# A change to a kernel

A Trainium2 kernel in raw Bass. Each change is traced through the code before it is run; then its result is given, and at the end why.

## The inputs

From the reference program:

~~~python
D_MODEL = 1024
BATCH = 1
SEQ = 256
DEPTH = 2
GRID_W = 64
CTX_LEN = 256
N_MIXERS = 4
BLOCK = 128
WINDOW = 128
WIN_HEADS = 16
WIN_KV = 4
WIN_HD = 64
AX_HEADS = 8
AX_KV = 2
AX_HD = 128
ML_HEADS = 4
ML_DK = 128
ML_DV = 256
ML_CHUNK = 128
D_FF = 2816
ROPE_THETA = 10000.0
EPS = 1e-6
NEG = -1e30
DEPTH_2 = 1
HEAD_DIM = 64
N_NSA_HEADS = 8
N_NSA_KV = 2
NSA_GROUP = N_NSA_HEADS // N_NSA_KV
N_FOX_HEADS = 8
D_NSA = N_NSA_HEADS * HEAD_DIM
D_FOX = N_FOX_HEADS * HEAD_DIM
D_MIX = D_NSA + D_FOX
D_KV = N_NSA_KV * HEAD_DIM
D_PROJ = D_NSA + 6 * D_KV + 3 * N_NSA_HEADS + 3 * D_FOX + N_FOX_HEADS
CMP_BLOCK = 32
CMP_STRIDE = 16
CMP_HIDDEN = 128
SEL_BLOCK = 64
SEL_TOPK = 16
WINDOW_2 = 512
Q_BLOCK = 128
N_EXPERTS = 32
TOP_K = 4
D_FF_2 = D_MODEL
SWIGLU_LIMIT = 7.0
SWIGLU_ALPHA = 1.702
PLE_DIM = 256
NEG_2 = -1e30
FORCED_SCORE = 1e9
_drawn_inputs = setup_inputs
def setup_inputs(seed=0):
    out = dict(first_inputs(seed))
    for name, value in second_inputs(seed + 1).items():
        if name != "x":
            out[name + "_2"] = value
    return out
def setup_inputs(seed=0):
    import zlib
    import numpy as np
    out = dict(_drawn_inputs(seed))
    spreads = {}
    factors = {'win_q_norm': 4.206,
     'win_k_norm': 3.993,
     'win_sink': 8.0,
     'pe_cmp_k_2': 3.532,
     'b_router_2': 3.022,
     'b_up_2': 8.0,
     'b_down_2': 8.0,
     'ln_ple_2': 150.082,
     'ln_f_2': 22.85}
    for name, (base, spread) in spreads.items():
        noise = np.random.default_rng([zlib.crc32(name.encode()), seed]).standard_normal(out[name].shape)
        drawn = base * np.exp(spread * noise) if base else spread * noise
        out[name] = jnp.asarray(drawn.astype(out[name].dtype))
    for name, factor in factors.items():
        out[name] = (out[name] * factor).astype(out[name].dtype)
    return out
~~~

## The kernel

This version passes the check below. Parts that the changes do not touch are left out, as marked.

~~~python
from contextlib import ExitStack
import numpy as np
import concourse.bass as bass
from concourse import mybir
F32 = mybir.dt.float32
F32R = mybir.dt.float32r
I32 = mybir.dt.int32
ALU = mybir.AluOpType
ACT = mybir.ActivationFunctionType
AX_X = mybir.AxisListType.X
P = 128
D = 1024
KC = D // P
T = 256
TT = 2 * T
# ... lines 16 to 63 left out
DENSE = dict(ada=48, qkv=6, win_out=4, up0=22, down0=11, sc_in=12, sc_out=4,
# ... lines 65 to 70 left out
ATT_GROUPS = {0: 4, 2: 5, 3: 6, 5: 7, 6: 8}
NORM_GROUPS = {1: 9, 2: 10, 3: 11}
ADA_BANK = [6 if g in NORM_GROUPS.values() else 7 for g in range(GROUPS)]
RUNS = [("ada", 0, 8), ("qkv", 2, 2), ("ada", 8, 4), ("qkv", 4, 2), ("qkv", 0, 2), ("ada", 12, 24), ("win_out", 0, 4), ("ada", 36, 4), ("up0", 0, 22),
        ("down0", 0, 11), ("ada", 40, 4), ("sc_in", 0, 12), ("sc_out", 0, 4), ("ada", 44, 4), ("up1", 0, 22), ("down1", 0, 11),
        ("w_in", 0, 11), ("cmp", 0, 2), ("w_out", 0, 4), ("moe", 0, CELLS), ("gate", 0, 4)]
def plan_weights():
# ... lines 78 to 85 left out
    for name, base, items in RUNS:
        if name in ("moe", "gate"):
            at = 0
        at += at % 2 if name == "ada" else 0
# ... lines 90 to 121 left out
def build(nc, wdense, wmoe, small_d, tab_d, tab2_d, x_d, ctx_d, p_d, wg_d, wr_d, bup_d, bdown_d, out_d):
    with ExitStack() as stack:
# ... lines 124 to 129 left out
        hT = sb("hT", [P, KC, TT])
        aT_ = sb("aT", [P, KC * TT])
        aT_at = nc.sbuf_base - KC * TT * 4
# ... lines 133 to 135 left out
        sq = sb("sq", [P, 2, TT])
        rstd = sb("rstd", [P, TT])
# ... lines 138 to 148 left out
        ps = stack.enter_context(nc.psum_tensor("ps", [P, 8, 512], F32))
# ... lines 150 to 175 left out
        ff_hi = placed("ff_hi", A_at, FC * TT)[:].rearrange("p (c t) -> p c t", c=FC)[:, :, 0:T]
        ff_lo = placed("ff_lo", A_at, FC * TT)[:].rearrange("p (c t) -> p c t", c=FC)[:, :, T:TT]
# ... lines 178 to 204 left out
        qall = A[:, 0:2048].rearrange("p (c t) -> p c t", c=8)
        kn = A[:, 4096:5120].rearrange("p (c t) -> p c t", c=2)
        kd = A[:, 5120:7168]
# ... lines 208 to 216 left out
        ff = A[:, 0:FC * TT].rearrange("p (c t) -> p c t", c=FC)
# ... lines 218 to 224 left out
        v_proj, v_ready, kd_ready = sem("v_proj"), sem("v_ready"), sem("kd_ready")
        att_s, att_l, att_nm = sem("att_s"), sem("att_l"), sem("att_nm")
# ... lines 227 to 244 left out
        def used(name, k):
            if name == "ada":
# ... lines 247 to 285 left out
        L2_spare = [[hT[:, 2, T + P * h:T + P * h + P], hT[:, h, T:TT]] for h in range(2)]
# ... lines 287 to 292 left out
        cmp_bias, cmp_L, cmp_PT = hT[:, 6, T:TT], hT[:, 7, T:TT], hT[:, 5, T:TT]
        cmp_v = hT[:, 3:5, T:TT]
# ... lines 295 to 407 left out
        def _(sp):
# ... lines 409 to 420 left out
            for name, base, items in RUNS[:RUNS.index(("w_in", 0, 11))]:
                run(name, base, items)
                if (name, base) == ("qkv", 2):
                    sp.dma_start(hT[:, :, T:TT], ctx_d).then_inc(ctx_in, 16)
# ... lines 425 to 437 left out
            sp.dma_start(hT[:, :, T:TT], wdense[PLAN["w_ple"]["source"]].rearrange("p (k n) -> p k n", k=KC)).then_inc(p_in, 16)
# ... lines 439 to 486 left out
        def _(pool):
            def dup_keys():
                for t in range(2):
                    pool.wait_ge(qk_rope, 24 + 3 * (t + 1))
                    pool.wait_ge(k_scaled, t + 1)
                    for g in range(2 * t, 2 * t + 2):
                        for half in range(2):
                            pool.tensor_copy(kd[64 * half:64 * half + 64, g * TT:(g + 1) * TT],
                                             kn[64 * (g % 2):64 * (g % 2) + 64, t, :]).then_inc(kd_ready, 1)
            def ffn(L):
                for j in range(FC):
                    pool.wait_ge(*ffn_at(L, "silu", j + 1))
                    pool.wait_ge(*ffn_at(L, "shift", j * 4 + 4))
                    pool.tensor_tensor(ff[:, j, T:TT], ffn_buf(2, j % 2), ffn_buf(1, j % 2), ALU.mult).then_inc(ffn_sem["act"], 1)
# ... lines 501 to 522 left out
            def slope_times_distance():
                pool.wait_ge(tab2_in, 16)
                for c in range(4):
                    if c >= 2:
                        pool.wait_ge(b_l, 2 * (3 * (c - 2) + 1) + 2)
                    for h in range(2):
                        head = 2 * c + h
                        pool.tensor_tensor(slopes[c % 2][:, h, :], table2("dist"), table2("slope", head, head + 1).broadcast_to([P, TT]),
# ... lines 531 to 542 left out
        def _(act):
# ... lines 544 to 591 left out
            def window_qkv():
                def ctx_square(c):
                    if c >= 4:
                        act.wait_ge(ctx_sum, c - 3)
                    act.activation(sq4[:, c % 4, :], hT[:, c, T:TT], ACT.Square).then_inc(ctx_sq, 1)
# ... lines 597 to 600 left out
                def query(t):
# ... lines 602 to 605 left out
                    act.activation(qall[:, t, :], qk_bank(t)[:, 0:T], ACT.Copy, scale=qg[:]).then_inc(q_gained, 1)
# ... lines 607 to 612 left out
                def ctx_root_():
                    act.wait_ge(ctx_sum, 8)
                    act.activation(rstd[:, T:TT], ps[:, 6, 0:T], ACT.Sqrt, bias=eps[:, 0:1]).then_inc(ctx_root, 1)
# ... lines 616 to 644 left out
                for k in range(4):
                    act.wait_ge(v_proj, 2 * (k // 2) + 2)
                    act.activation(vall[:, k, :], ps[:, 6 + k // 2, (k % 2) * 256:(k % 2 + 1) * 256], ACT.Copy).then_inc(v_ready, 1)
            def win_attention():
# ... lines 649 to 670 left out
                for c in range(10):
# ... lines 672 to 677 left out
                    if c - 1 in ATT_GROUPS:
                        ada_copy(ATT_GROUPS[c - 1])
# ... lines 680 to 682 left out
            def ffn(L):
                up, down = f"up{L}", f"down{L}"
                def rounded(j):
                    act.wait_ge(*ffn_at(L, "act", j + 1))
                    act.activation(ff_hi[:, j], ff[:, j, T:TT], ACT.Copy).then_inc(ffn_sem["act_hi"], 1)
# ... lines 688 to 728 left out
            def block2_in():
                for f in range(16):
# ... lines 731 to 738 left out
                    elif f < 4:
                        for g in range(2):
                            for half in range(2):
                                act.activation(kd2[64 * half:64 * half + 64, g, f - 2, :], src[64 * g:64 * g + 64, :],
# ... lines 743 to 812 left out
            def norm_out():
                act.wait_ge(norm_sum, 8 * 5 + 8)
                act.activation(rstd[:, T:TT], ps[:, 0, T:TT], ACT.Sqrt, bias=eps[:, 0:1], scale=2.0).then_inc(norm_root, 1)
# ... lines 816 to 888 left out
            def ple():
# ... lines 890 to 900 left out
                act.activation(rstd[:, 0:T], ps[:, 3, T:TT], ACT.Sqrt, bias=eps[:, 0:1]).then_inc(norm_root, 1)
# ... lines 902 to 945 left out
        def _(dve):
# ... lines 947 to 970 left out
            def invert(n):
                cols = slice(0, NORMS[n]["T"] * NORMS[n]["groups"])
                dve.wait_ge(norm_root, n + 1)
                dve.reciprocal(rstd[:, cols], rstd[:, cols]).then_inc(norm_inv, 1)
            def norm(n, src=None, first=None):
# ... lines 976 to 990 left out
                        dve.tensor_tensor(lo, aL[:, c, :], hi, ALU.subtract).then_inc(norm_lo, 1)
                if n == 5:
                    dve.wait_ge(root_taken, 1)
                    dve.reciprocal(rstd[:, 0:T], rstd[:, 0:T]).then_inc(nsa_inv, 1)
                    dve.wait_ge(nsa_inv, 1)
                elif n > 0:
                    invert(n)
                if n != 5:
                    dve.wait_ge(norm_inv, n + 1)
                for c in range(KC + 1):
                    if n == 5 and c == 3:
                        dve.wait_ge(norm_root, n + 1)
                        dve.reciprocal(rstd[:, T:TT], rstd[:, T:TT]).then_inc(norm_inv, 1)
                    if n == 5 and c == 4:
                        dve.wait_ge(norm_inv, n + 1)
                    if c < KC:
                        scale(c)
                    if c == 0 and first:
                        split_item(*first)
                    if c >= 1 and x["split"]:
                        split(c - 1)
            def window_qkv():
                def rope(t):
                    dst = qall[:, t, :] if t < 8 else kn[:, t - 8, 0:T]
                    b = t % 2
                    dve.wait_ge(qk_rot, t + 1)
                    if t >= 2:
                        dve.wait_ge(qk_rope, 3 * (t - 1))
                    dve.tensor_tensor(rope_tmp[:, b, :], ps[:, 4, 0:T], table("sin"), ALU.mult).then_inc(qk_rope, 1)
                    dve.tensor_tensor(dst, dst, table("cos"), ALU.mult).then_inc(qk_rope, 1)
                    dve.wait_ge(qk_rope, 3 * t + 2)
                    dve.tensor_tensor(dst, dst, rope_tmp[:, b, :], ALU.add).then_inc(qk_rope, 1)
                def ctx_scale(*chunks):
                    for c in chunks:
                        dve.scalar_tensor_tensor(out=ctx_f[:, c, :], in0=hT[:, c, T:TT], scalar=ag[:, 0, c, 1:2], in1=rstd[:, T:TT],
                                                 op0=ALU.mult, op1=ALU.mult).then_inc(ctx_scaled, 1)
                def ctx_rest(*chunks):
                    for c in chunks:
                        dve.wait_ge(ctx_rounded, c + 1)
                        dve.scalar_tensor_tensor(out=ctx_lo[:, c, :], in0=ctx_f[:, c, :], scalar=mod[:, c, 1:2], in1=ctx_hi[:, c, :].bitcast(F32),
                                                 op0=ALU.add, op1=ALU.subtract).then_inc(ctx_split, 1)
                def key(j):
                    dve.wait_ge(k_root, j + 1)
                    dve.reciprocal(rt[:, j, :], rt[:, j, :]).then_inc(k_inv, 1)
                    dve.wait_ge(k_inv, j + 1)
                    dve.scalar_tensor_tensor(out=kn[:, j, :], in0=qk_bank(8 + j), scalar=vec("k_gain"), in1=rt[:, j, :],
                                             op0=ALU.mult, op1=ALU.mult).then_inc(k_scaled, 1)
                dve.wait_ge(consts_in, 48)
                split_item("qkv", QKV_ORDER[2])
                rope(0)
                rope(1)
                rope(2)
                modulation(QKV_GROUPS[3])
                split_item("qkv", QKV_ORDER[3])
                rope(3)
                dve.wait_ge(ctx_root, 1)
                dve.reciprocal(rstd[:, T:TT], rstd[:, T:TT]).then_inc(ctx_inv, 1)
                rope(4)
                dve.wait_ge(ctx_inv, 1)
                ctx_scale(0, 1, 2)
                split_item("qkv", QKV_ORDER[4])
                rope(5)
                ctx_scale(3, 4, 5)
                ctx_rest(0, 1, 2)
                modulation(QKV_GROUPS[6])
                rope(6)
                ctx_scale(6, 7)
                ctx_rest(3, 4, 5)
                split_item("qkv", QKV_ORDER[5])
                rope(7)
                ctx_rest(6, 7)
                dve.wait_ge(q_root, 1)
                dve.reciprocal(rq, q_rt).then_inc(q_inv, 1)
                dve.tensor_scalar(nsink, vec("sink"), -1.0, None, ALU.mult).then_inc(q_inv, 1)
                dve.wait_ge(q_inv, 1)
                dve.tensor_scalar(nrq, rq, -1.0, None, ALU.mult).then_inc(q_inv, 1)
                key(0)
                key(1)
                rope(8)
                rope(9)
# ... lines 1071 to 1077 stand in the diff
                        dve.wait_ge(kd_ready, 8)
# ... lines 1079 to 1084 stand in the diff
                        for s in range(2):
                            at = 4 * c + 2 * s + b
                            ins = dve.tensor_scalar(st[:, 4 + 2 * b + s:5 + 2 * b + s], st[:, 2 * b + s:2 * b + s + 1], nrq[:, at:at + 1],
                                                    nsink[:, 2 * c + b:2 * c + b + 1], ALU.mult, ALU.min)
                        ins.then_inc(att_nm, 1)
                def sums(c):
                    st = stats[:, 32 * (c % 2):32 * (c % 2) + 32]
                    dve.wait_ge(att_e, 6 * c + 6)
                    dve.tensor_tensor(st[:, 16:20], st[:, 8:12], st[:, 12:16], ALU.add).then_inc(att_inv, 1)
                    dve.wait_ge(att_inv, 2 * c + 1)
                    dve.reciprocal(st[:, 20:24], st[:, 16:20]).then_inc(att_inv, 1)
                    dve.wait_ge(att_inv, 2 * c + 2)
                    for b in range(2):
                        for s in range(2):
                            L = winL(c, b)[:, s, :]
                            dve.tensor_scalar(L, L, st[:, 20 + 2 * b + s:21 + 2 * b + s], None, ALU.mult).then_inc(att_p, 1)
                def rest(c):
                    dve.wait_ge(norm_hi, NORMS[0]["split1"] + c + 1)
                    dve.tensor_tensor(aL_lo[:, c, :], ps[:, 6, 0:T], aL_hi[:, c, :].bitcast(F32), ALU.subtract).then_inc(norm_lo, 1)
                dve.wait_ge(q_inv, 3)
                for c in range(9):
                    if c < 8:
                        scores(c)
                    if c >= 1:
                        sums(c - 1)
                    if c >= 2:
                        rest(c - 2)
                    if c - 2 in ATT_GROUPS:
                        modulation(ATT_GROUPS[c - 2])
                split_item("win_out", 0)
                rest(7)
                split_item("win_out", 1)
            def residual(signal, Tn, gate, splits, first=0):
                for n in range(KC):
                    if n in splits:
                        split_item(*splits[n])
                    dve.wait_ge(signal, first + n + 1)
                    for s in range(Tn // T):
                        dst = hT[:, n, s * T:(s + 1) * T]
                        y = ps[:, n, s * T:(s + 1) * T]
                        dve.scalar_tensor_tensor(out=dst, in0=y, scalar=mod[:, gate + n, s:s + 1], in1=dst,
                                                 op0=ALU.mult, op1=ALU.add).then_inc(h_updated, 1)
            def first_two(n, name):
                norm(n)
                split_item(name, 1)
                modulation(NORM_GROUPS[n])
            def ffn(L, after):
                up, down = f"up{L}", f"down{L}"
                def rest(j):
                    dve.wait_ge(*ffn_at(L, "act_hi", j + 1))
                    dve.tensor_tensor(ff_lo[:, j], ff[:, j, T:TT], ff_hi[:, j].bitcast(F32), ALU.subtract).then_inc(ffn_sem["act_lo"], 1)
                split_item(up, 2)
                for j in range(FC):
                    b = j % 2
                    for s in range(2):
                        y, c = ffn_bank(j, s), ffn_buf(s, b)
                        dve.wait_ge(*ffn_at(L, "center", j * 2 + s + 1))
                        dve.scalar_tensor_tensor(out=c[:, 1:T], in0=y[:, 0:T - 1], scalar=conv(L, 0, s)[:, j:j + 1], in1=c[:, 1:T],
                                                 op0=ALU.mult, op1=ALU.add).then_inc(ffn_sem["shift"], 1)
                        dve.wait_ge(*ffn_at(L, "shift", j * 4 + 2 * s + 1))
                        dve.scalar_tensor_tensor(out=c[:, 0:T - 1], in0=y[:, 1:T], scalar=conv(L, 2, s)[:, j:j + 1], in1=c[:, 0:T - 1],
                                                 op0=ALU.mult, op1=ALU.add).then_inc(ffn_sem["shift"], 1)
                    if 0 < j < FC - 2:
                        split_item(up, j + 2)
                    if j >= FC - 2:
                        split_item(down, j + 2 - FC)
                    if j >= 1:
                        rest(j - 1)
                rest(FC - 1)
                for k in range(2, 11):
                    split_item(down, k)
                dve.wait_ge(mod_ready, modulated(NORM_GROUPS[2 * L + 1]))
                residual(ffn_sem["down"], T, 48 * L + 40, {4: (after, 0)}, KC * L)
            def short_conv():
                def rest(n):
                    dve.wait_ge(norm_hi, NORMS[2]["split1"] + n + 1)
                    dve.tensor_tensor(sc_lo[:, n, :], A[:, n * T:(n + 1) * T], sc_hi[:, n, :].bitcast(F32), ALU.subtract).then_inc(norm_lo, 1)
                for n in range(KC):
                    b = n % 2
                    for k in sc_due(n):
# ... lines 1165 to 1423 left out
            def experts(M, n_route=None):
# ... lines 1425 to 1455 left out
                rows(slice(0, 1))
# ... lines 1457 to 1527 left out
            dve.wait_ge(mod_ready, modulated(max(ATT_GROUPS.values())))
# ... lines 1529 to 1555 left out
        def _(pe):
# ... lines 1557 to 1562 left out
            def split_tile(out, name, k, half, a_hi, a_lo, signal=None):
                n, b, cols = split_count(name, k), split_buf(name, k), slice(half * P, half * P + P)
# ... lines 1565 to 1573 left out
            def first_tiles(outs, name, items, signal, turn=None):
                x = NORMS[dict(qkv=0, up0=1, sc_in=2, up1=3, w_in=4, w_out=5, gate=6)[name]]
                tiles = [(outs[2 * i + half], k, split_buf(name, k), slice(half * P, half * P + P))
                         for i, k in enumerate(items) for half in range(2)]
# ... lines 1578 to 1591 left out
            def split_tokens(outs, name, k, a_hi, a_lo, signal, first=0):
# ... lines 1593 to 1595 left out
                for s, out in enumerate(outs):
                    for c in range(KC):
                        tokens = slice((first + s) * P, (first + s + 1) * P)
# ... lines 1599 to 1602 left out
            def ada(g, between=lambda: None):
                if g:
                    pe.wait_ge(mod_ready, modulated(g - 1))
                for a in range(2):
                    pair = PLAN["ada"]["first"][GROUP * g + 2 * a:GROUP * g + 2 * a + 2]
                    for x in pair:
                        pe.wait_ge(landed[x["cell"]], x["landed"])
                    c = pair[0]["cell"]
                    w = ring[:, c * CELL:(c + 2) * CELL].rearrange("p (q k n) -> p k q n", q=2, k=KC)
                    for k in range(2):
                        for t in range(4):
                            mm = pe.matmul(ps[32 * t:32 * t + 32, ADA_BANK[g], :], conds[:, 2 * t + k, 2 - 2 * a:34 - 2 * a], w[:, 2 * t + k],
                                           start=(a == 0 and k == 0), stop=(a == 1 and k == 1))
                        if a == 0 and k == 0:
                            between()
                    mm.then_inc(ada_out, 1)
# ... lines 1619 to 1624 left out
            def first_groups():
                pe.wait_ge(conds_ready, 2)
                first_sums()
                for g in range(FIRST_GROUPS):
                    ada(g)
# ... lines 1630 to 1634 left out
            def norm(n):
# ... lines 1636 to 1641 left out
                if n in NORM_GROUPS:
                    pe.wait_ge(h_updated, NORMS[n]["ready"] - 1)
                    ada(NORM_GROUPS[n], sums)
                else:
                    sums()
            def window_qkv():
                heads = table("head_mean")[:, 0:P:HD]
                def query_sums(t):
                    pe.wait_ge(qk_sq, t + 1)
                    for s in range(2):
                        mm = pe.matmul(ps[:, 2, 4 * t + 2 * s:4 * t + 2 * s + 2], q_sq[:, t % 2, s * P:(s + 1) * P], heads, start=True, stop=True)
                    mm.then_inc(qk_ss, 1)
                def key_sums(j):
                    pe.wait_ge(qk_sq, 9 + j)
                    if j == 1:
                        pe.wait_ge(q_gained, 8)
                    pe.matmul(ps[:, (3, 1)[j], :], table("head_mean"), sq[:, j, :], start=True, stop=True).then_inc(qk_ss, 1)
                def rotate(t):
                    src = qall[:, t, :] if t < 8 else kn[:, t - 8, 0:T]
                    if t < 8:
                        pe.wait_ge(q_gained, t + 1)
                    else:
                        pe.wait_ge(k_scaled, t - 7)
                    if t >= 1:
                        pe.wait_ge(qk_rope, 3 * (t - 1) + 1)
                    pe.matmul(ps[:, 4, 0:T], table("rot"), src, start=True, stop=True).then_inc(qk_rot, 1)
                def ctx_sums(*chunks):
                    for c in chunks:
                        pe.wait_ge(ctx_sq, c + 1)
                        pe.matmul(ps[:, 6, 0:T], table("mean"), sq4[:, c % 4, :], start=(c == 0), stop=(c == KC - 1)).then_inc(ctx_sum, 1)
                def key_half(j, s):
                    bank = qk_bank(8 + j)[:, s * T:(s + 1) * T]
                    if s == 0:
                        split_tile(bank, "qkv", 0, j, aL_hi, aL_lo)
                    else:
                        pe.wait_ge(ctx_split, KC)
                        split_tile(bank, "qkv", 0, j, ctx_hi, ctx_lo, qk_proj)
                def values(s):
                    hi, lo = (aL_hi, aL_lo) if s < 2 else (ctx_hi, ctx_lo)
                    split_tokens([ps[:, 6 + s // 2, (s % 2) * 256:(s % 2) * 256 + 256]], "qkv", 1, hi, lo, v_proj, s % 2)
                def after(t):
                    query_sums(t)
                    rotate(t)
                def query(t):
                    pe.wait_ge(q_gained, {4: 1, 5: 2, 6: 3, 7: 5}[t])
                    split_tile(qk_bank(t)[:, 0:T], "qkv", 2 + t // 2, t % 2, aL_hi, aL_lo, qk_proj)
                first_tiles([qk_bank(t)[:, 0:T] for t in range(4)], "qkv", QKV_ORDER[:2], qk_proj)
                ada(QKV_GROUPS[3])
                after(0)
                query(4)
                ctx_sums(0, 1, 2, 3)
                after(1)
                after(2)
                ada_turn(QKV_GROUPS[3])
                query(5)
                after(3)
                after(4)
                ctx_sums(4, 5, 6, 7)
                query(6)
                after(5)
                ada(QKV_GROUPS[6])
                query(7)
                after(6)
                ada_turn(QKV_GROUPS[6])
                pe.wait_ge(q_gained, 7)
                key_half(0, 0)
                after(7)
                pe.wait_ge(q_gained, 8)
                key_half(1, 0)
                key_half(0, 1)
                key_half(1, 1)
                key_sums(0)
                pe.wait_ge(ctx_root, 1)
                values(0)
                key_sums(1)
                values(1)
                rotate(8)
                pe.wait_ge(mod_ready, modulated(max(QKV_GROUPS.values())))
                values(2)
                values(3)
                rotate(9)
# ... lines 1723 to 1736 stand in the diff
                            n = 4 * c + 2 * b + s
                            pe.wait_ge(att_p, n + 1)
                            if n >= 2:
                                pe.wait_ge(att_pt, n - 1)
                            for k in range(4):
                                mm = pe.transpose(ps[:, 4 + s, k * P:(k + 1) * P], winL(c, b)[:, s, k * P:(k + 1) * P], ident)
                            mm.then_inc(att_t, 1)
                def outputs(c):
                    g = c // 2
                    pe.wait_ge(att_pt, 4 * c + 4)
                    if c >= 1:
                        pe.wait_ge(norm_lo, NORMS[0]["split1"] + c)
                    for k in range(4):
                        for b in range(2):
                            mm = pe.matmul(ps[64 * b:64 * b + 64, 6, 0:T], vall[:, k, g * HD:(g + 1) * HD], winPT[b][:, k, :],
                                           start=(k == 0), stop=(k == 3))
                    mm.then_inc(att_o, 1)
                pe.wait_ge(qk_rope, 24)
# ... lines 1755 to 1760 stand in the diff
                    if c < 7:
# ... lines 1762 to 1775 stand in the diff
                for n in range(KC):
                    split_tile(ps[:, n, 0:T], name, n // 2, n % 2, hi, lo, signal)
                norm(after)
            def ffn(L):
                up, down = f"up{L}", f"down{L}"
                first_tiles([ps[:, t, 0:T] for t in range(4)], up, (0, 1), ffn_sem["up"], NORM_GROUPS[2 * L + 1])
                for j in range(2, FC):
                    if j >= 3:
                        pe.wait_ge(*ffn_at(L, "shift", 4 * (j - 2)))
                    for s in range(2):
                        split_tile(ffn_bank(j, s), up, j, s, aL_hi, aL_lo, ffn_sem["up"])
                pe.wait_ge(*ffn_at(L, "shift", 4 * (FC - 2)))
                pe.wait_ge(mod_ready, modulated(NORM_GROUPS[2 * L + 1]))
                for j in range(11):
                    b = split_buf(down, j)
                    hi, lo = (w[:, b].rearrange("p k n -> p (k n)").rearrange("p (k n) -> p k n", k=2) for w in (wd_hi, wd_lo))
                    pe.wait_ge(split_hi, split_count(down, j))
                    if j < 10:
                        for group in ((2, 3, 6, 7), (4, 5, 0, 1)) if j == 0 else (range(KC),):
                            for k in range(2):
                                kk = 2 * j + k
                                pe.wait_ge(*ffn_at(L, "act_lo", kk + 1))
                                for n in group:
                                    if kk == 0 and n in (4, 0):
                                        pe.wait_ge(*ffn_at(L, "shift", 4 * (FC - 1 if n else FC)))
                                    pe.matmul(ps[:, n, 0:T], hi[:, k, n * P:(n + 1) * P], ff_hi[:, kk], start=(kk == 0), stop=False)
                                    pe.matmul(ps[:, n, 0:T], hi[:, k, n * P:(n + 1) * P], ff_lo[:, kk], start=False, stop=False)
                        pe.wait_ge(split_lo, split_count(down, j))
                        for n in range(KC):
                            for k in range(2):
                                mm = pe.matmul(ps[:, n, 0:T], lo[:, k, n * P:(n + 1) * P], ff_hi[:, 2 * j + k], start=False, stop=False)
                        mm.then_inc(ffn_sem["fed"], 1)
                    else:
                        pe.wait_ge(*ffn_at(L, "act_lo", FC))
                        pe.wait_ge(split_lo, split_count(down, j))
                        for n in range(KC):
                            for k in range(2):
                                kk, cols = 2 * j + k, slice(n * P, (n + 1) * P)
                                pe.matmul(ps[:, n, 0:T], hi[:, k, cols], ff_hi[:, kk], start=False, stop=False)
                                pe.matmul(ps[:, n, 0:T], hi[:, k, cols], ff_lo[:, kk], start=False, stop=False)
                                mm = pe.matmul(ps[:, n, 0:T], lo[:, k, cols], ff_hi[:, kk], start=False, stop=(k == 1))
                            mm.then_inc(ffn_sem["down"], 1)
                norm(2 * L + 2)
            def short_conv():
                first_tiles([ps[:, t, 0:T] for t in range(4)], "sc_in", (0, 1), sc_proj, NORM_GROUPS[2])
                for n in range(4, 24):
                    m, kind = n // 3, n % 3
                    if m >= 2 and kind == 0:
                        pe.wait_ge(sc_mix, m - 1)
                    split_tile(ps[:, 3 * (m % 2) + kind, 0:T], "sc_in", n // 2, n % 2, aL_hi, aL_lo, sc_proj)
                pe.wait_ge(sc_mix, KC)
                pe.wait_ge(mod_ready, modulated(NORM_GROUPS[2]))
                project("sc_out", sc_hi, sc_lo, NORMS[2]["split1"], sc_out, 3)
            def block2_in():
                copied = [4, 8, 12, 16] + list(range(17, 29))
                pe.wait_ge(gw_in, 32)
                first_tiles([ps[:, t, 0:T] for t in range(4)], "w_in", (0, 1), in_proj)
                f = 4
                for item in range(2, 11):
                    if item in (2, 9, 10):
                        bank = {2: 4, 9: 5, 10: 6}[item]
                        split_tokens([ps[:, bank, s * T:(s + 1) * T] for s in range(2)], "w_in", item, aL_hi, aL_lo, tm_proj)
                        continue
                    for half in range(2):
                        pe.wait_ge(in_copied, copied[f - 4])
                        split_tile(ps[:, f % 4, 0:T], "w_in", item, half, aL_hi, aL_lo, in_proj)
                        f += 1
                for s in range(2):
                    for k in range(KC):
                        mm = pe.matmul(ps[:, 7, s * NE:(s + 1) * NE], aL[:, k, s * P:(s + 1) * P], gw[:, 0, k, :],
                                       start=(k == 0), stop=(k == KC - 1))
                mm.then_inc(tm_proj, 1)
            def compress2():
                pe.wait_ge(in_copied, 28)
                for k in range(2):
                    pe.wait_ge(tm_copied, k + 1)
                    c = PLAN["cmp"]["first"][k]["cell"]
                    has_landed(pe, "cmp", k)
                    w = ring[:, c * CELL:(c + 1) * CELL].rearrange("p (l n) -> p l n", l=16)
                    pos = vec("pe_k" if k == 0 else "pe_v")
# ... lines 1856 to 1872 left out
            def attention2():
                def scores(n):
                    c, kind = kind_units[n]
                    wait(pe, b_l, 2 * n - 2)
                    if kind == 3:
                        for h in range(2):
                            for s in range(2):
# ... lines 1880 to 1884 left out
                                rows = slice(64 * h, 64 * h + 64)
                                mm = pe.matmul(out, q2[rows, c, 1, s * P:(s + 1) * P], kf2[rows, c, 0:(s + 1) * P], start=False, stop=True)
                    else:
                        for s in range(2):
                            for h in range(2):
                                rows = slice(64 * h, 64 * h + 64)
# ... lines 1891 to 1900 left out
                def outputs(n):
# ... lines 1902 to 1911 left out
                    for t in (1, 0):
                        cols = slice(P, T) if t else slice(0, T)
                        pt = slice(T, T + P) if t else slice(0, T)
# ... lines 1915 to 1925 left out
                def cmp_scores():
                    pe.wait_ge(cmp_ready, 3)
                    for s in range(2):
                        for head in range(8):
                            rows, at = slice(64 * (head % 2), 64 * (head % 2) + 64), (8 * s + head) * 16
# ... lines 1931 to 1997 left out
            def experts(M):
# ... lines 1999 to 2007 left out
                def up(j, p):
                    w = up_cells(4 * j)
                    for half in range(2):
                        pe.wait_ge(pair_landed[2 * j + half], landings + 16 * p + 16)
# ... lines 2012 to 2024 left out
                def combine(p, first=False, last=False):
                    pe.wait_ge(moe["ohT"], since(M, "ohT") + p + 1)
                    pe.wait_ge(moe["y"], since(M, "y") + p + 1)
                    for n in range(4):
                        for h in range(2):
                            rows, f = slice(h * CAP, (h + 1) * CAP), 4 * h + n
# ... lines 2031 to 2080 left out
            def ple():
                x = NORMS[6]
                def low(n):
                    k, cols = n // 2, slice(n % 2 * P, n % 2 * P + P)
# ... lines 2085 to 2088 left out
                def high(n, c):
                    k, cols = n // 2, slice(n % 2 * P, n % 2 * P + P)
# ... lines 2091 to 2099 left out
                pe.matmul(ps[:, 3, T:TT], table("mean"), norm6_acc, start=True, stop=True).then_inc(norm_sum, 8)
# ... lines 2101 to 2126 left out
            pe.wait_ge(mod_ready, modulated(max(ATT_GROUPS.values())))
# ... lines 2128 to 2156 left out
def _tables():
# ... lines 2158 to 2171 left out
    band = np.zeros((P, 2, TT), np.float32)
# ... lines 2173 to 2262 left out
~~~

## The check

Each version is built for the chip and then run in the instruction-level simulator with its race detector on. The run must end, and the outputs must be finite and agree with the reference within bounds. A version can fail by a data race, a semaphore race, a deadlock, NaN or inf, wrong values, a read of memory that it has not written, or a refusal by the build. The simulator fills memory that was never written with NaN and refuses most reads of bytes that still belong to an earlier tile.

## Change 1, to the kernel above

~~~diff
--- before.py
+++ after.py
@@ -1071,7 +1071,6 @@
             def win_attention():
                 def scores(c):
                     st = stats[:, 32 * (c % 2):32 * (c % 2) + 32]
-                    dve.wait_ge(att_s, c + 1)
                     if c >= 3:
                         dve.wait_ge(att_t, 4 * (c - 2))
                     if c == 2:
@@ -1079,6 +1078,7 @@
                     for b in range(2):
                         dve.memset(st[:, 30:31], 0.0)
                         for s in range(2):
+                            dve.wait_ge(att_s, 4 * c + 2 * b + s + 1)
                             dve.tensor_tensor_reduce(winL(c, b)[:, s, :], ps[:, 2 * b + s, :], table("band", s * TT, (s + 1) * TT), 1.0, -3e38,
                                                      ALU.add, ALU.max, st[:, 2 * b + s:2 * b + s + 1]).then_inc(att_l, 1)
                         dve.wait_ge(att_l, 4 * c + 2 * b + 2)
@@ -1723,14 +1723,13 @@
             def win_attention():
                 def scores(c):
                     g = c // 2
-                    if c >= 1:
-                        pe.wait_ge(att_l, 4 * c)
-                    for s in range(2):
-                        for b in range(2):
-                            half = slice(64 * b, 64 * b + 64)
-                            mm = pe.matmul(ps[:, 2 * b + s, :], qall[half, c, s * P:(s + 1) * P], kd[half, g * TT:(g + 1) * TT],
-                                           start=True, stop=True)
-                    mm.then_inc(att_s, 1)
+                    for b in range(2):
+                        half = slice(64 * b, 64 * b + 64)
+                        for s in range(2):
+                            if c >= 1:
+                                pe.wait_ge(att_l, 4 * (c - 1) + 2 * b + s + 1)
+                            pe.matmul(ps[:, 2 * b + s, :], qall[half, c, s * P:(s + 1) * P], kd[half, g * TT:(g + 1) * TT],
+                                      start=True, stop=True).then_inc(att_s, 1)
                 def transposes(c):
                     for b in range(2):
                         for s in range(2):
@@ -1755,6 +1754,8 @@
                 pe.wait_ge(kd_ready, 4)
                 pe.wait_ge(k_scaled, 2)
                 scores(0)
+                pe.wait_ge(v_ready, 4)
+                ada(ATT_GROUPS[0])
                 for c in range(10):
                     if c == 3:
                         pe.wait_ge(kd_ready, 8)
@@ -1762,14 +1763,13 @@
                         scores(c + 1)
                     if c == 1:
                         pe.wait_ge(qk_rope, 30)
-                        pe.wait_ge(v_ready, 4)
                     if c >= 2:
                         outputs(c - 2)
                     if c - 2 in ATT_GROUPS:
                         ada_turn(ATT_GROUPS[c - 2])
                     if 1 <= c < 9:
                         transposes(c - 1)
-                    if c - 1 in ATT_GROUPS:
+                    if c > 1 and c - 1 in ATT_GROUPS:
                         ada(ATT_GROUPS[c - 1])
             def project(name, hi, lo, split0, signal, after):
                 pe.wait_ge(norm_lo, split0 + KC)
~~~

### Trace

1. The diff, hunk by hunk.
- DVE `scores(c)`: the single wait `att_s >= c + 1` goes. A wait `att_s >= 4c + 2b + s + 1` enters before each `tensor_tensor_reduce`, which reads bank `2b + s` and writes `winL(c, b)[:, s]` and a `st` column.
- PE `scores(c)`: the loops become b outer, s inner. Each matmul waits `att_l >= 4(c-1) + 2b + s + 1` (c >= 1) and increments `att_s` itself.
- PE before the c loop: `v_ready >= 4` and `ada(ATT_GROUPS[0])`, group 4 on `ADA_BANK[4]`, are added after `scores(0)`.
- PE c == 1: the `v_ready` wait goes.
- PE guard: `c > 1 and c - 1 in ATT_GROUPS`.

2. Counts of `att_s`. PE now adds 4 per c, in order (b,s) = (0,0), (0,1), (1,0), (1,1), so the increment for (c,b,s) has number 4c+2b+s+1. At c=0 DVE waits for 1, 2, 3, 4; at c=3 for 13 to 16; at c=7 for 29 to 32. PE's last increment is 32. All increments come from PE matmuls, and the Trainium skill's tensor page has MATMULs complete in program order, so value n names exactly the first n matmuls. No other `att_s` wait is printed. The ACT attention lines are left out, so an old-style wait there cannot be inspected.

3. Counts of `att_l`. DVE increments once per reduce, again in order (b,s), and its own wait `4 * c + 2 * b + 2` is unchanged. For c=1, PE waits 1, 2, 3, 4 before writing banks 0, 1, 2, 3. Value 1 is the reduce that read bank 0 at c=0; value 3 is the one that read bank 2. At c=4 the waits are 13 to 16; at c=7, 25 to 28. Each wait is the completion of the previous reader of precisely that bank.

4. Can PE and DVE now collide in PSUM? With `att_l` at 1, PE writes bank 0 for c=1 while DVE may read bank 1 for c=0. With `att_s` at 1, DVE reads bank 0 while PE writes banks 1 to 3. The PSUM page makes a collision a matter of bank and quadrant, and these are different banks. DVE reads bank `2b+s` only after that bank's own matmul, and PE rewrites it only after that read. `start=True` clears bits in its own bank only. Closed.

5. Row tiles. b=0 uses rows 0 to 63 and b=1 rows 64 to 127, so the matmuls may run in different row tiles. They would collide only in one bank; b=0 has banks 0 and 1, b=1 has 2 and 3. The next `scores` writes a bank only after DVE read it. Closed.

6. Did the removed group wait protect anything else? At c=0 the first matmul already stands behind PE's `qk_rope >= 24`, `kd_ready >= 4` and `k_scaled >= 2`, and behind all of PE's `window_qkv` matmuls, including `rotate(9)`. So `att_s >= 1` carries the same history, short of the three sibling matmuls. Those siblings read `qall[half, c]` and `kd`. Could `winL` overlap these? Its placement is left out. But `qall` chunks to 7 and `kd` are read through the last c while the `winL` slots are rewritten from c=3 on; an overlap with a part still to be read at a later c would destroy inputs still needed, in either version. So the sibling matmuls are likely not a new hazard. `att_t` and `kd_ready >= 8` waits stay.

7. The `st` columns. `dve.memset(st[:, 30:31], 0.0)` at c can now run before any matmul of c. Its column is touched by no other printed instruction except the DVE memset itself. Columns 4 to 7 of parity c%2 are rewritten after `sums(c - 2)`, which waited `att_e >= 6(c-2)+6`; that sits before `scores(c)` in the DVE loop. At c=2, `sums(0)` ran in trip 1. The reduce's columns 0 to 3 were last read by DVE's own `tensor_scalar`, two rounds earlier; its `att_nm` increment comes before the exps that `att_e` counts, so the `att_e` wait in `sums(c - 2)` covers that read too. Closed.

8. The moved `ada(4)`. Group 4 is not in `NORM_GROUPS.values()` (9, 10, 11), so its bank is 7. `values(2)` and `values(3)` left data in bank 7 (`6 + s // 2`), and ACT copies it out for k=2, 3, raising `v_ready` to 4. The new wait stands directly before `ada`, so the bank is drained. Earlier, `ada` for group 3 used bank 7 too; the `mod_ready` wait before `values(2)` covered it.

9. Can the wait for `v_ready` at this place hang? ACT's four copies end its `window_qkv` and need `v_proj >= 4`, which comes from PE's `values(0..3)`, all issued before. DVE's `window_qkv` ends with `rope(9)`, which needs `qk_rot` from PE's `rotate(9)`, also before. Neither printed chain needs PE attention work beyond `scores(0)`. Some ACT lines in `window_qkv` are left out, but the PE part that they follow is complete at that point.

10. Can `ada(4)` wait for ever on its own terms? It waits `mod_ready >= modulated(3)`, the value already awaited as `max(QKV_GROUPS.values())` if the groups are 2 and 3, ahead of `ATT_GROUPS`' first, 4. DVE issues `modulation(QKV_GROUPS[6])` in `window_qkv`. For `landed`, items 16 to 19 belong to `("ada", 12, 24)`; the runs before are ada 0 to 15 and all qkv items, whose splits and matmuls are issued by the end of `window_qkv`. A cell reused for item 16 was held by an earlier item, so its release does not need attention. The `used` lines are left out in part, but nothing printed makes a later event the release.

11. Who consumes group 4? ACT `ada_copy(4)` at its c=1, PE `ada_turn(4)` at c-2=0, DVE `modulation(4)` at c=2. All follow the earlier `ada(4)`. Nothing printed between it and c=2 writes bank 7: `scores` use 0 to 3, `transposes` 4 and 5, `outputs` 6. Guard: c=1 is skipped, c=3, 4, 6, 7 issue groups 5, 6, 7, 8. Each group is issued once and in order, so `ada_out` counts keep their meaning.

12. The removed `v_ready` at c=1 guarded `outputs(0)`, which reads `vall` and writes bank 6. PE meets the same wait earlier in program order. `qk_rope >= 30` still precedes `transposes(0)`, whose bank 4 the ropes read. At c=3, `kd_ready >= 8` still precedes `scores(4)`. Closed.

13. Progress of the cycle: PE `scores(1)` needs `att_l` 1 to 4, and DVE gives them after `att_s` 1 to 4, which `scores(0)` gave before `ada(4)`. DVE `sums(0)` follows DVE `scores(1)`, which needs only PE trip 0. For c=3 DVE waits `att_t >= 4`, from `transposes(0)` in PE trip 1; PE `scores(3)` comes in trip 2 and waits `att_l` of c=2, which needs no `att_t`. No cycle.

14. Weighing. No printed line yields a fault. The riskiest new access is PE writing bank 0 for c+1 while DVE still works on banks 1 to 3 of c; `pe.wait_ge(att_l, 4 * (c - 1) + 2 * b + s + 1)` closes it per bank. The earlier use of bank 7 is closed by `pe.wait_ge(v_ready, 4)`. What remains is an unseen `att_s` reader or ring release. The forecast is a pass.

Verdict before the run: it passes the check (chance of passing: 88 in 100).

### Result

The version passed the check. It also gave the right result on a Trainium2 chip.

## Why change 1 passed

A near version failed with a data race:

~~~text
PsumBankConflict: PSUM bank conflict (core 0): PE WRITE(ps) and the earlier Activation READ(ps) both use PSUM bank 7, partitions 0-31, and nothing orders them: the earlier instruction is Activation instruction #74 and engine PE is only synchronized with Activation instructions through #70.
Prior Instruction I-1059 : ACT Activation wait:S[v_proj]>=4 out=[dt.float32@A_set+7936:[[11264, 128], [1, 256]]] in=[dt.float32@ps_set+3840:[[4096, 128], [1, 256]], 0, 1, 0] func=ActivationFunctionType.Copy  update:S[v_ready]++1
[cut]
~~~

From that version to this one:

~~~diff
--- before.py
+++ after.py
@@ -1755,4 +1755,5 @@
                 pe.wait_ge(k_scaled, 2)
                 scores(0)
+                pe.wait_ge(v_ready, 4)
                 ada(ATT_GROUPS[0])
                 for c in range(10):
@@ -1763,5 +1764,4 @@
                     if c == 1:
                         pe.wait_ge(qk_rope, 30)
-                        pe.wait_ge(v_ready, 4)
                     if c >= 2:
                         outputs(c - 2)
~~~

The easiest place to break is bank 7. By `ADA_BANK`, group 4 is not in `NORM_GROUPS.values()`, so `ada(ATT_GROUPS[0])` writes `ps[32 * t:32 * t + 32, 7, :]`. `values(2)` and `values(3)` left V projections there, and ACT drains them with the copies k = 2 and 3, each raising `v_ready`. The fourth increment is the last copy. `pe.wait_ge(v_ready, 4)` directly before `ada` therefore puts both reads first.

The near version had that wait only at `c == 1`, after `ada`. Its message names ACT reading at `ps_set+3840`: 7 * 512 + 256, the k = 3 copy with `v_proj>=4` and `v_ready++`. The PE write covers partitions 0-31, the t = 0 slice. PE was synchronized with ACT only through #70, the copy being #74.

The deciding rule comes from the message: two engines on one bank and quadrant need an order. The PSUM page states the same collision rule for the chip. In the passing kernel before the change, `ada(4)` came at c = 1, behind the `v_ready` wait of that trip.

The finer score handoff also holds: `att_s` and `att_l` both count 4c + 2b + s + 1, bank by bank, and both engines run b outside s. The supplied result includes a correct chip run.

The trace in hindsight. The forecast was right. Step 8 decided it: bank 7, the copies k = 2 and 3, and the wait placed before `ada`. Steps 2, 3 and 13 correctly settle the score counts and progress.

Step 10 is false where it says "the runs before are ada 0 to 15": the runs before `("ada", 12, 24)` hold ada 0 to 11; items 12 to 15 open that same run. The conclusion does not change.

Step 6 left the overlap of `winL` with other buffers to an argument over unprinted placement. Step 10 rested on partly left-out ring release lines, and step 2 on unprinted ACT waits. The pass settles these doubts for this version, and the pass shows no hang in the moved `ada`.

To carry over. When a matmul group is moved earlier into a PSUM bank that another engine still drains, check that the wait for the last draining copy moves ahead of it too; when one group wait is split per bank, recount both semaphores in both loop orders.
